# A change to a kernel

A Trainium2 kernel in Tile. Each change is traced through the code before it is run; then its result is given, and at the end why.

## The inputs

From the reference program:

~~~python
D_MODEL = 1024
BATCH = 1
SEQ = 1024
DEPTH = 1
CHUNK = 64
HEAD_DIM = 64
M_HEADS = 4
R_HEADS = 6
W_HEADS = 6
M_WIDTH = M_HEADS * HEAD_DIM
R_WIDTH = R_HEADS * HEAD_DIM
W_WIDTH = W_HEADS * HEAD_DIM
MIX_WIDTH = M_WIDTH + R_WIDTH + W_WIDTH
CONV_WIDTH = 4
W_LORA = 64
A_LORA = 64
G_LORA = 128
D_FF = -(-8 * D_MODEL // (3 * 256)) * 256
M_COLS = 4 * M_WIDTH + 2 * M_HEADS
R_COLS = 4 * R_WIDTH
W_COLS = 3 * W_WIDTH + W_LORA + A_LORA + G_LORA
P_COLS = M_COLS + R_COLS + W_COLS
RMS_EPS = 1e-6
HEAD_LN_EPS = 1e-5
RWKV_LN_EPS = 64e-5
ROPE_BASE = 10000.0
M_INIT = -1e30
kernel_name = "hybrid_mlstm_retention_rwkv7_trunk"
_first_inputs = setup_inputs
_narrow_inputs = setup_inputs
~~~

The reference program's inputs, by name, type and shape:

~~~text
x: float32 [1, 1024, 1024]
w_in: float32 [1, 1024, 3976]
ln1_g: float32 [1, 1024]
ln2_g: float32 [1, 1024]
lnf_g: float32 [1024]
m_conv: float32 [1, 4, 512]
m_b_i: float32 [1, 4]
m_b_f: float32 [1, 4]
m_ln_g: float32 [1, 256]
rw_mu: float32 [1, 1408]
rw_w0: float32 [1, 384]
rw_w_up: float32 [1, 64, 384]
rw_a0: float32 [1, 384]
rw_a_up: float32 [1, 64, 384]
rw_g_up: float32 [1, 128, 384]
rw_k_k: float32 [1, 384]
rw_k_a: float32 [1, 384]
rw_r_k: float32 [1, 384]
rw_ln_g: float32 [1, 384]
rw_ln_b: float32 [1, 384]
w_out: float32 [1, 1024, 1024]
w_gate: float32 [1, 1024, 2816]
w_up: float32 [1, 1024, 2816]
w_down: float32 [1, 2816, 1024]
~~~

## The kernel

This version passes the check below. Parts that the changes do not touch are left out, as marked.

~~~python
import math
from contextlib import ExitStack
from itertools import islice
import numpy as np
import concourse.bass as bass
import concourse.tile as tile
from concourse import mybir
from concourse._compat import with_exitstack
F32 = mybir.dt.float32
F32R = mybir.dt.float32r
AF = mybir.ActivationFunctionType
ALU = mybir.AluOpType
AX = mybir.AxisListType
PSUM = bass.MemoryType.PSUM
DRAM = bass.MemoryType.DRAM
P = 128
T = 1024
D = 1024
HF = 512
KT = 8
DH = 64
NC64 = 16
D_FF = 2816
FT = D_FF // P
# ... lines 25 to 27 left out
VEC = {}
# ... lines 29 to 36 left out
CST = {}
# ... lines 38 to 46 left out
def trunk_kernel(ctx: ExitStack, tc: tile.TileContext, a: dict, out: bass.AP):
    nc = tc.nc
    V, S, G, PE, SY = nc.vector, nc.scalar, nc.gpsimd, nc.tensor, nc.sync
    const = ctx.enter_context(tc.tile_pool(name="const", bufs=1))
    act = ctx.enter_context(tc.tile_pool(name="act", bufs=4))
    dram = ctx.enter_context(tc.tile_pool(name="dram", bufs=1, space=DRAM))
    WRAW, WHL = 3, 4
# ... lines 54 to 58 left out
    def acc_tile():
        return ps_a.tile([P, HF], F32, name="acc", tag="acc")
    def misc_tile():
        return ps_m.tile([P, HF], F32, name="misc", tag="misc")
    def chain_tile():
        return ps_c.tile([P, HF], F32, name="chain", tag="chain")
    vec = const.tile([P, NVEC], F32, name="vec")
    SY.dma_start(out=vec, in_=a["vec"])
    def vc(name, i=0):
        lo = VEC[name][0] + i
        return vec[:, lo:lo + 1]
    def cc(name):
        lo, hi = CST[name]
        return cst[:, lo:hi]
    def split_hi(hi, src, scale=1.0):
        S.activation(hi, src, AF.Copy, scale=scale)
    def split_lo(lo, src, hi, eng=None):
        (eng or V).tensor_tensor(lo, src, hi.bitcast(F32), ALU.subtract)
    def w_tile(k, n, name, dtype, bufs):
        return wp.tile([P, 528], dtype, name=name, tag=name, bufs=bufs)[:, 0:k * n].rearrange("p (k c) -> p k c", k=k)
    def w_part(src):
        raw = w_tile(*src.shape[1:], "wraw", F32, WRAW)
        SY.dma_start(out=raw, in_=src)
        return raw
    def w_split(raw, eng=None):
        hi, lo = (w_tile(*raw.shape[1:], n, F32R, WHL) for n in ("whi", "wlo"))
        split_hi(hi, raw)
        split_lo(lo, raw, hi, eng)
        return [(hi[:, j, :], lo[:, j, :]) for j in range(hi.shape[1])]
    def split_parts(parts, eng=None):
        return [w for p in parts for w in w_split(p, eng)]
    def load_w(src, eng=None):
        return split_parts([w_part(src[:, k:k + 4]) for k in (0, 4)], eng)
    def three(ps, w, xh, xl, ks=range(KT)):
        for k in ks:
            hi, lo = w[k]
            PE.matmul(ps, lhsT=hi, rhs=xh[:, k, :], start=(k == 0), stop=False)
            PE.matmul(ps, lhsT=hi, rhs=xl[:, k, :], start=False, stop=False)
            PE.matmul(ps, lhsT=lo, rhs=xh[:, k, :], start=False, stop=(k == KT - 1))
    clock, events = [0.0], {}
    def signal(name, after=0.0):
        events[name] = clock[0] + after
    def weave(gens, sharing):
        live = [[0.0, None, g] for g in gens + sharing]
        holder = None
        while live:
            ready = [math.inf if (holder and s is not holder and s[2] in sharing) else
# ... lines 106 to 120 left out
    QUARTERS = (range(0, 2), range(2, 4), range(4, 6), range(6, 8))
    PART = 6 * 0.214
    def rms_stats(pool, acc, ntt, tag, dst):
        ps = misc_tile()
        for t in range(ntt):
            for j, s in enumerate(acc):
                PE.matmul(ps[:, t:t + 1], lhsT=s[:, t * P:(t + 1) * P], rhs=ones1, start=(j == 0), stop=(j == len(acc) - 1))
        ms = pool.tile([P, KT], F32, name="ms", tag=f"ms{tag}")
        V.tensor_scalar(ms[:, :ntt], ps[:, :ntt], 1.0 / D, RMS_EPS, ALU.mult, ALU.add)
        G.tensor_tensor(dst[:, :ntt], ms[:, :ntt], neghalf[:, :ntt], ALU.pow)
    def rms_expand(ps, rstd, t0, n):
        for t in range(n):
            PE.matmul(ps[:, t * P:(t + 1) * P], lhsT=rstd[:, t0 + t:t0 + t + 1].broadcast_to([P, P]),
                      rhs=ident, start=True, stop=True)
    two = (0, 1)
# ... lines 136 to 148 left out
    big = ctx.enter_context(tc.tile_pool(name="big", bufs=2))
    ph1 = ctx.enter_context(ExitStack())
    sb = ph1.enter_context(tc.tile_pool(name="sb", bufs=1, reuse_waits="tile"))
    at = ph1.enter_context(tc.tile_pool(name="at", bufs=1, reuse_waits="tile"))
# ... lines 153 to 164 left out
    def etmp(n=HF, name="e"):
        return ev.tile([P, 516], F32, name=name, tag="ev")[:, 0:n]
    xh, xl = zip(*([act.tile([P, KT, HF], F32R, name="act", tag="act") for _ in two] for _ in two))
    raw = [big.tile([P, KT, HF], F32, name="x_raw", tag="E") for _ in two]
    cst = const.tile([P, NCST], F32, name="cst")
    def load_x(h, k, n=2):
        SY.dma_start(out=raw[h][:, k:k + n], in_=a["xT"][:, k:k + n, h * HF:(h + 1) * HF])
# ... lines 172 to 174 left out
    first = [[w_part(a["w_cm"][0][:, 0:4])]]
# ... lines 176 to 180 left out
    SY.dma_start(out=cst, in_=a["cst"])
    first += [w_cm(2), [sb.tile([P, KT, P], F32, name="first_w", tag="kb")]]
    SY.dma_start(out=first[2][0], in_=a["w_cm"][5])
# ... lines 184 to 201 left out
    SY.dma_start(out=up, in_=a["wa_up"])
    sums = [[tmp(name="sqa") for _ in two] for _ in two]
    def split_x(h, k):
        xt, hi = raw[h][:, k, :], xh[h][:, k, :]
        S.activation(hi, xt, AF.Copy, scale=vc("ln1_g", k))
        V.scalar_tensor_tensor(xl[h][:, k, :], in0=xt, scalar=vc("ln1_g", k), in1=hi.bitcast(F32),
                               op0=ALU.mult, op1=ALU.subtract)
    def square_x(h, k):
        xt, acc = raw[h][:, k, :], sums[h][k % 2]
        sq = tmp(name="sq") if k > 1 else acc
# ... lines 212 to 226 left out
    def scale_x():
# ... lines 228 to 230 left out
        ps = misc_tile()
        rms_expand(ps, rstd, 4 * h, 4)
        S.copy(out=RS[:, h * HF:(h + 1) * HF], in_=ps)
# ... lines 234 to 242 left out
    first[0] = first[0][0] + first[0][1]
    first[1] = split_parts(first[1])
# ... lines 245 to 248 left out
    first[2] = [(w_hi[:, k, :], w_lo[:, k, :]) for k in range(KT)]
    def proj(*tiles, ws=None, between=iter(())):
        ws = ws or [load_w(a["w_cm"][idx], V) for idx, _ in tiles]
        for h in range(2):
            for (idx, done), w in zip(tiles, ws):
                ps = acc_tile()
# ... lines 255 to 287 left out
    def rwkv_proj():
        rp = lambda: tmp((P, HF + 1), "rp")
        tiles = [shift_mix(0, rp, lambda: sb.tile([P, HF], F32, name="wa", tag="wa", bufs=2), take_wa)]
        for i in range(3):
            if i:
                yield f"taken{i - 1}"
            for n, j in (("r", 2), ("k", 5), ("v", 8)):
                def take(h, m, n=n, i=i):
                    rkv[n, i, h] = m
                    if n == "v":
                        signal(f"rkv{i}{h}", 1.5)
# ... lines 299 to 314 left out
    def rwkv_half(i, h, r, k, v):
        ch = slice(i * P, (i + 1) * P)
        pa = misc_tile()
        PE.matmul(pa, lhsT=up[64:128, ch], rhs=wa[h][64:128, :], start=True, stop=True)
        th = tmp(name="th")
        S.activation(th, pa, AF.Tanh, scale=0.5, bias=ha0[:, i:i + 1])
        kk = tmp(name="kk")
        S.activation(kk, k, AF.Copy, scale=vc("k_k", i))
# ... lines 323 to 331 left out
        S.activation(t1, th, AF.Identity, scale=hka[:, i:i + 1], bias=oka[:, i:i + 1])
        V.tensor_tensor(k, k, t1, ALU.mult)
        V.scalar_tensor_tensor(t1, in0=r, scalar=vc("r_k", i), in1=k, op0=ALU.mult, op1=ALU.mult)
        pb = misc_tile()
        PE.matmul(pb, lhsT=cc("bones"), rhs=t1, start=True, stop=True)
        V.tensor_tensor(t1, pb, v, ALU.mult)
        S.activation(t1, t1, AF.Identity, bias=vc("ln_b", i))
        SY.dma_start(out=add_dram[h][i], in_=t1)
        X = sb.tile([P, 8, 2, 64], F32, name="X", tag="X", bufs=2)
# ... lines 341 to 344 left out
        S.copy(out=X[64:128, 1::2, 0, :], in_=p4[64:128, :, 0, :])
        S.copy(out=X[0:64, 0::2, 1, :], in_=p4[0:64, :, 1, :])
        S.copy(out=X[64:128, 0::2, 0, :], in_=p4[0:64, :, 0, :])
        S.copy(out=X[0:64, 1::2, 1, :], in_=p4[64:128, :, 1, :])
        pw = misc_tile()
        PE.matmul(pw, lhsT=up[0:64, ch], rhs=wa[h][0:64, :], start=True, stop=True)
        cs = tmp(name="cs")
        S.activation(cs, pw, AF.Tanh, scale=0.5, bias=hw0[:, i:i + 1])
# ... lines 353 to 359 left out
        S.activation(ek, cs, AF.Exp, scale=EDEC)
# ... lines 361 to 372 left out
        E = big.tile([P, 8, 2, 256], F32, name="E", tag="E")
# ... lines 374 to 420 left out
    def rwkv_inverse():
        for i in range(3):
            for h in range(2):
                yield f"ab{i}{h}"
                E, ab_d = hv_E[i, h]
# ... lines 426 to 474 left out
    def rwkv_chain_pair(i):
        st = None
        for h in range(2):
            yield f"inv{i}{h}"
            yield f"prep{i}{h}"
            E, X, dl = (hv[i, h][n] for n in ("E", "X", "dl"))
            for c in range(8):
# ... lines 482 to 488 left out
                first, last = h == 0 and c == 0, h == 1 and c == 7
                if first:
                    st = sb.tile([P, 64], F32, name="st", tag="st", bufs=2)
# ... lines 492 to 512 left out
                    nst = sb.tile([P, 64], F32, name="st", tag="st", bufs=2)
# ... lines 514 to 525 left out
                if not last:
                    st = nst
# ... lines 528 to 534 left out
    def rwkv_out():
        yield "gate"
        for i in range(3):
            for h in range(2):
                yield f"prep{i}{h}"
                for b in range(2):
# ... lines 541 to 543 left out
                    add, ga = gate(), gate()
                    SY.dma_start(out=add, in_=add_dram[h][i][:, sl])
                    SY.dma_start(out=ga, in_=gate_dram[h][3 + i][:, sl])
                    G.tensor_tensor(add, add, ga, ALU.mult)
# ... lines 548 to 553 left out
                    pt = misc_tile()[:, 0:256]
# ... lines 555 to 560 left out
                    V.tensor_tensor(gl, gl, add, ALU.add)
                    if i < 2:
                        SY.dma_start(out=yw_dram[h][i][:, sl], in_=gl)
                    else:
                        yh, yl = yT[h]
                        split_hi(yh[:, 7, sl], gl)
                        split_lo(yl[:, 7, sl], gl, yh[:, 7, sl])
                    yield 0.9, 0.0
    def rwkv_gate():
        gup = a_tile("gup")
        SY.dma_start(out=gup, in_=a["g_up"])
        def take(h, s):
            S.activation(s, s, AF.Tanh, scale=0.5)
            V.tensor_scalar(s, s, 0.5, 0.5, ALU.mult, ALU.add)
            for i in range(3):
                pg = misc_tile()
                PE.matmul(pg, lhsT=gup[:, i * P:(i + 1) * P], rhs=s, start=True, stop=True)
                for w in range(2):
                    g = etmp(name="g")
                    S.activation(g, pg, AF.Copy, scale=1.0 if w else vc("ln_g", i))
                    SY.dma_start(out=gate_dram[h][3 * w + i], in_=g)
        yield from proj(shift_mix(1, lambda: etmp(HF + 1, "gp"), lambda: etmp(name="sgl"), take))
        signal("gate", 5.0)
        yield 5.0, 0.0
    def mlstm_proj(j):
        carry = sb.tile([P, 3], F32, name="carry3", tag="carry3", bufs=2)
        def conv(h, ps):
            p = etmp(HF + 3, "mp")
            if h == 0:
                G.memset(p[:, 0:3], 0.0)
            else:
                G.tensor_copy(p[:, 0:3], carry)
            evict(ps, h, p[:, 3:HF + 3])
            if h == 0:
                G.tensor_copy(carry, p[:, HF:HF + 3])
            cv = etmp(name="cv")
            S.activation(cv, p[:, 3:HF + 3], AF.Copy, scale=vc("conv", 4 * j + 3))
            for w in range(3):
                V.scalar_tensor_tensor(cv, in0=p[:, w:w + HF], scalar=vc("conv", 4 * j + w), in1=cv,
                                       op0=ALU.mult, op1=ALU.add)
            th = etmp(name="mth")
            S.activation(th, cv, AF.Tanh, scale=0.5)
            V.tensor_scalar(th, th, 0.5, 0.5, ALU.mult, ALU.add)
# ... lines 604 to 606 left out
    def tok_proj(g, ts=range(KT)):
        n = 264 if g == 0 else 256
        vh = {0: (0, 4), 5: (0, 4), 6: (0, 2)}.get(g)
        gc = {1: slice(0, 256), 6: slice(128, 256), 7: slice(0, 256)}.get(g)
        nv = vh[1] if vh else 0
        w = []
        for part in [w_part(a[f"w_tm{g}"][:, k:k + 2]) for k in range(0, KT, 2)]:
            if nv:
                heads = part[:, :, 0:64 * nv].rearrange("p k (h d) -> p k h d", d=64)
                mean = sb.tile([P, 2, nv], F32, name="wmean", tag="wmean", bufs=2)
                V.tensor_reduce(mean, heads, AX.X, ALU.add)
                V.tensor_scalar(mean, mean, 1.0 / 64, None, ALU.mult)
                G.tensor_tensor(heads, heads, mean.unsqueeze(3).broadcast_to([P, 2, nv, 64]), ALU.subtract)
            w += w_split(part, V)
        for t in ts:
            ps = acc_tile()
            o = ps[:, 0:n]
# ... lines 624 to 630 left out
            vt = etmp(256, "vt")
            if g == 0:
                S.activation(vt, o[:, 0:256], AF.Copy, scale=rstd[:, t:t + 1])
                S.activation(GT[:, :, t, :], o[:, 256:264].rearrange("p (w h) -> p w h", h=4), AF.Copy, scale=rstd[:, t:t + 1])
            elif g in (2, 3, 4):
                v4, o4 = (z.rearrange("p (h x d) -> p h x d", x=2, d=32) for z in (vt, o))
                cs = rot[:, t, :].rearrange("p (w x d) -> p w x d", w=2, x=2)
                b4 = etmp(256, "vb").rearrange("p (h x d) -> p h x d", x=2, d=32)
# ... lines 639 to 644 left out
                G.tensor_tensor(v4, v4, b4, ALU.add)
            elif vh:
# ... lines 647 to 650 left out
            if gc:
                S.activation(vt[:, gc], o[:, gc], AF.Tanh, scale=rhalf[:, t:t + 1])
                G.tensor_scalar(vt[:, gc], vt[:, gc], 0.5, 0.5, ALU.mult, ALU.add)
# ... lines 654 to 660 left out
    def a_tile(name, n=384, parts=P):
        return at.tile([P, 384], F32, name=name, tag="a", bufs=11)[0:parts, 0:n]
    rot = at.tile([P, KT, P], F32, name="rot", tag="rot")
    SY.dma_start(out=rot, in_=a["rot"])
    def mlstm_gates():
        lanes = [a_tile("gl", parts=32).rearrange("p (n t) -> p n t", n=3) for _ in two]
        ones, gi, gf, t0, t1, gg = (lanes[n // 3][:, n % 3] for n in range(6))
        G.memset(ones, 1.0)
        pt = misc_tile()
        for w in range(2):
            PE.transpose(out=pt[0:32, w * P:(w + 1) * P], in_=GT[:, w].rearrange("p c h -> p (c h)"), identity=ident)
        V.tensor_scalar(gi, pt[0:32, 0:P], vc("b_i")[0:32], None, ALU.add)
        V.tensor_scalar(gf, pt[0:32, P:2 * P], vc("b_f")[0:32], None, ALU.add)
        V.scalar_tensor_tensor(t0, in0=gf, scalar=-1.0, in1=gf, op0=ALU.mult, op1=ALU.min)
        S.activation(t0, t0, AF.Exp)
        S.activation(t0, t0, AF.Ln, bias=1.0)
        V.scalar_tensor_tensor(t0, in0=gf, scalar=0.0, in1=t0, op0=ALU.min, op1=ALU.subtract)
        V.tensor_tensor_scan(gf, data0=ones, data1=t0, initial=0.0, op0=ALU.mult, op1=ALU.add)
        V.tensor_tensor(gg, gi, gf, ALU.subtract)
        V.tensor_tensor_scan(t1, data0=ones, data1=gg, initial=M_INIT, op0=ALU.mult, op1=ALU.max)
        bl_d = dram.tile([2, 32], F32, name="bl_d", tag="bl_d")
        SY.dma_start(out=bl_d[0].unsqueeze(1), in_=t1[:, P - 1:P])
        SY.dma_start(out=bl_d[1].unsqueeze(1), in_=gf[:, P - 1:P])
# ... lines 684 to 687 left out
        G.memset(mp[:, 0:1], M_INIT)
        V.tensor_tensor_scan(mp[:, 1:9], data0=m2[:, 0], data1=m2[:, 1], initial=M_INIT, op0=ALU.max, op1=ALU.add)
        mp_d = dram.tile([32], F32, name="mp_d", tag="mp_d")
        SY.dma_start(out=mp_d.rearrange("(c h) -> h c", h=4), in_=mp[:, 0:8])
        mpl = at.tile([32, 1], F32, name="mpl", tag="mpl")
        SY.dma_start(out=mpl, in_=mp_d.unsqueeze(1))
# ... lines 694 to 696 left out
        g_d = dram.tile([32, P], F32, name="g_d", tag="g_d")
        SY.dma_start(out=g_d, in_=t1)
        V.tensor_tensor(gf, gf, t1, ALU.add)
        S.activation(gf, gf, AF.Exp, scale=-1.0)
        S.activation(gi, t1, AF.Exp, scale=-1.0, bias=mpl)
        S.activation(t0, gg, AF.Exp, bias=ng)
        V.tensor_scalar(t0, t0, 0.125, None, ALU.mult)
        dec = at.tile([32, 1], F32, name="dec", tag="dec")
        S.activation(dec, mpl, AF.Exp, bias=ng)
        d_d = dram.tile([32], F32, name="d_d", tag="d_d")
        SY.dma_start(out=d_d.unsqueeze(1), in_=dec)
# ... lines 708 to 712 left out
        pt = misc_tile()
        for w, z in enumerate((gg, gf, gi, t0)):
            PE.transpose(out=pt[:, w * 32:(w + 1) * 32], in_=z, identity=ident[0:32, 0:32])
        S.copy(out=tok, in_=pt[:, 0:P].rearrange("p (w c h) -> p w c h", w=4, c=8))
        mg.update(g_d=g_d, decr=decr, gs=tok[:, 0], emr=tok[:, 1], iw=tok[:, 2], sw=tok[:, 3])
    CS, RR = {}, {}
    def head_norm(y, n, eps, sq, gate):
        S.activation(sq, y, AF.Square)
        var = sb.tile([P, 8], F32, name="var", tag="var", bufs=2)[:, 0:n]
        V.tensor_reduce(var, sq, AX.X, ALU.add)
        norm_factor(y, var, n, eps)
        G.tensor_tensor(y, y, gate, ALU.mult)
    def norm_factor(y, var, n, eps):
        V.tensor_scalar(var, var, 1.0 / 64, eps, ALU.mult, ALU.add)
        G.tensor_tensor(var, var, neghalf[:, 0:n], ALU.pow)
        G.tensor_tensor(y, y, var.unsqueeze(2).broadcast_to([P, n, 64]), ALU.mult)
    def chunk_of(c):
        return c // 4, slice((c % 4) * P, (c % 4) * P + P)
    def mlstm_load(c):
        h2, sl = chunk_of(c)
        qT, kT = (a_tile("mq", 256).rearrange("p (k t) -> p k t", k=2) for _ in two)
# ... lines 734 to 736 left out
        G.memset(MV[:, :, 64:65], 1.0)
        SY.dma_start(out=MV[:, :, 0:64], in_=v_dram[h2][sl, 0:256].rearrange("p (h d) -> p h d", d=64))
        ws = []
        for q in range(2):
            w = a_tile("w", 256).rearrange("p (h t) -> p h t", h=2)
            SY.dma_start(out=w, in_=mg["g_d"][4 * c + q:4 * c + 4:2, :].unsqueeze(0).broadcast_to([P, 2, P]))
            G.tensor_tensor(w, w, cc("causal").unsqueeze(1).broadcast_to([P, 2, P]), ALU.add)
            for p in range(2):
                hd = 2 * p + q
                S.activation(w[:, p, :], w[:, p, :], AF.Exp, scale=-1.0, bias=mg["gs"][:, c, hd:hd + 1])
            ws.append(w)
        return qT, kT, MV, ws
    def mlstm_chunk(c, qT, kT, MV, ws):
        h2, sl = chunk_of(c)
        og = a_tile("og", 256)
        SY.dma_start(out=og, in_=v_dram[h2][sl, 256:512])
        hh = a_tile("hh", 260).rearrange("p (h d) -> p h d", h=4)
        for q in range(2):
            rows = rows_of(q)
            pss = misc_tile()
            for p in range(2):
                PE.matmul(pss[:, p * P:(p + 1) * P], lhsT=kT[rows, p, :], rhs=qT[rows, p, :], start=True, stop=True)
            V.scalar_tensor_tensor(ws[q], in0=pss[:, 0:256].rearrange("p (a b) -> p a b", a=2), scalar=0.125, in1=ws[q],
                                   op0=ALU.mult, op1=ALU.mult)
            po = misc_tile()
            p4 = po[:, 0:260].rearrange("p (w a e) -> p w a e", w=2, a=2)
            for p in range(2):
                PE.matmul(p4[:, 0, p, :], lhsT=ws[q][:, p, :], rhs=MV[:, 2 * p + q, :], start=True, stop=True)
# ... lines 765 to 767 left out
            if c:
                V.tensor_tensor(dst, p4[:, 1], mg["iw"][:, c, q::2].unsqueeze(2).broadcast_to([P, 2, 65]), ALU.mult)
                V.tensor_tensor(dst, dst, p4[:, 0], ALU.add)
            else:
                V.tensor_copy(dst, p4[:, 0])
        if c < KT - 1:
            pk = misc_tile()
            for p in range(2):
                PE.transpose(out=pk[:, p * P:(p + 1) * P], in_=kT[:, p, :], identity=ident)
            ks = a_tile("mks", 256).rearrange("p (h d) -> p h d", d=64)
            V.tensor_tensor(ks, pk[:, 0:256].rearrange("p (h d) -> p h d", d=64),
                            mg["sw"][:, c, :].unsqueeze(2).broadcast_to([P, 4, 64]), ALU.mult)
            pc = misc_tile()
            p3 = pc[:, 0:130].rearrange("p (a e) -> p a e", a=2)
            for p in range(2):
                for q in range(2):
                    PE.matmul(p3[rows_of(q), p, :], lhsT=ks[:, 2 * p + q, :], rhs=MV[:, 2 * p + q, :], start=True, stop=True)
            nw = at.tile([P, 2, 65], F32, name="CS", tag="CS", bufs=2)
            if c == 0:
                S.copy(out=nw, in_=p3)
            else:
                for p in range(2):
                    V.scalar_tensor_tensor(nw[:, p, :], in0=CS["t"][:, p, :], scalar=mg["decr"][:, c, p:p + 1],
                                           in1=p3[:, p, :], op0=ALU.mult, op1=ALU.add)
            CS["t"] = nw
        return hh, og
    def mlstm_finish(c, hh, og):
        h2, sl = chunk_of(c)
        y = hh[:, :, 0:64]
        dn = at.tile([P, 4], F32, name="dn", tag="dn", bufs=2)
        V.scalar_tensor_tensor(dn, in0=hh[:, :, 64], scalar=-1.0, in1=hh[:, :, 64], op0=ALU.mult, op1=ALU.max)
# ... lines 799 to 802 left out
        SY.dma_start(out=ym_dram[h2][sl].rearrange("p (h d) -> p h d", d=64), in_=y)
    def ret_load(c):
        h2, sl = chunk_of(c)
        tiles = []
        for w in range(3):
            z = a_tile("rqkv"[0] + "qkv"[w])
            SY.dma_start(out=z, in_=v_dram[h2][sl, 512 + 384 * w:896 + 384 * w])
            tiles.append(z)
        return tiles
    def ret_chunk(c, qt, kt, RV):
        h2, sl = chunk_of(c)
        qkT = []
        for z in (qt, kt):
            pk = misc_tile()
# ... lines 817 to 819 left out
            S.copy(out=zT, in_=pk[:, 0:384].rearrange("p (k t) -> p k t", k=3))
            qkT.append(zT)
        qT, kT = qkT
        y = a_tile("ry").rearrange("p (h d) -> p h d", d=64)
        for q in range(2):
            rows = rows_of(q)
            pss = misc_tile()
# ... lines 827 to 831 left out
            po = misc_tile()
# ... lines 833 to 839 left out
        if c < KT - 1:
            pr = misc_tile()
            p3 = pr[:, 0:192].rearrange("p (a e) -> p a e", a=3)
            for p in range(3):
                for q in range(2):
                    hd = slice((2 * p + q) * 64, (2 * p + q) * 64 + 64)
                    PE.matmul(p3[rows_of(q), p, :], lhsT=kt[:, hd], rhs=RV[:, hd], start=True, stop=True)
            nw = at.tile([P, 3, 64], F32, name="RR", tag="RR", bufs=2)
            if c:
                V.tensor_tensor(nw, p3, RR["t"], ALU.add)
# ... lines 850 to 854 left out
    def ret_finish(c, y):
        h2, sl = chunk_of(c)
        rg = a_tile("rg").rearrange("p (h d) -> p h d", d=64)
        SY.dma_start(out=rg, in_=v_dram[h2][sl, 1664:2048].rearrange("p (h d) -> p h d", d=64))
        head_norm(y, 6, 1e-5, a_tile("ysq").rearrange("p (h d) -> p h d", d=64), rg)
    def ret_store(c, y):
        h2, sl = chunk_of(c)
        yh, yl = yT[h2]
        pt = misc_tile()
        for p in range(3):
            PE.transpose(out=pt[:, p * P:(p + 1) * P], in_=y[:, 2 * p:2 * p + 2, :].rearrange("p h d -> p (h d)"), identity=ident)
# ... lines 866 to 872 stand in the diff
            yield f"mlstm{h}"
            yield f"proj{h}"
            yh, yl = yT[h]
            for t in range(0, 4, 2):
                ym = tmp((P, 2, 256), "ym")
                SY.dma_start(out=ym, in_=ym_dram[h][t * P:(t + 2) * P].rearrange("(t p) c -> p t c", p=P))
                yield 0.0, 4.0
                for k in range(2):
                    pt = misc_tile()[:, 0:256]
                    for j in range(2):
                        PE.transpose(out=pt[:, j * P:(j + 1) * P], in_=ym[:, j, k * P:(k + 1) * P], identity=ident)
                    sl = slice(t * P, (t + 2) * P)
                    S.activation(yh[:, k, sl], pt, AF.Copy, scale=vc("m_ln_g", k))
                    V.scalar_tensor_tensor(yl[:, k, sl], in0=pt, scalar=vc("m_ln_g", k), in1=yh[:, k, sl].bitcast(F32),
                                           op0=ALU.mult, op1=ALU.subtract)
                yield 0.4, MIX
            for i in range(2):
# ... lines 890 to 892 left out
                split_hi(yh[:, 5 + i], yw)
                split_lo(yl[:, 5 + i], yw, yh[:, 5 + i])
            yield f"out{9 + 2 * h}"
            yield f"ret{h}"
            signal(f"normed{h}", 2.0)
    def out_proj():
        nonlocal norm2
        for h in range(2):
            yield f"normed{h}"
            yh, yl = yT[h]
            x = big.tile([P, KT, HF], F32, name=f"x2_{h}", tag="E")
# ... lines 904 to 909 stand in the diff
                for ks in QUARTERS:
                    three(ps, w, yh, yl, ks)
# ... lines 912 to 924 stand in the diff
        rs = const.tile([P, 4], F32, name=f"rs{h}", tag=f"rs{h}")
        rms_stats(const, [sqa], 4, f"b{h}", rs)
        yield
        yield
        pr = misc_tile()
        rms_expand(pr, rs, 0, 4)
        hh_ = act.tile([P, KT, HF], F32R, name="act", tag="act")
        hl_ = act.tile([P, KT, HF], F32R, name="act", tag="act")
# ... lines 933 to 940 stand in the diff
                yield
    def fillers():
        yield from rwkv_gate()
        yield from tok_proj(0)
        for j in range(4):
            yield from mlstm_proj(j)
        mlstm_gates()
        yield from tok_proj(1)
        signal("qkv_m", 5.0)
        for g in range(2, 5):
            yield from tok_proj(g)
        for h in range(2):
# ... lines 953 to 956 left out
            yT.append([act.tile([P, KT, HF], F32R, name="act", tag="act") for _ in two])
            signal(f"proj{h}", 5.0)
    def attention():
        mlstm = ("mlstm", 2.6, mlstm_load, mlstm_chunk, mlstm_finish, None)
        ret = ("ret", 4.0, ret_load, ret_chunk, ret_finish, ret_store)
        for (name, cost, load, chunk, finish, store), start, ts in (
            (mlstm, "qkv_m", range(KT)), (ret, "qkv_r0", range(4)), (ret, "qkv_r1", range(4, KT)),
        ):
            yield start
            args, before = load(ts.start), None
            yield 0.0, 6.0
            for t in ts:
                y = chunk(t, *args)
                if t < ts.stop - 1:
                    args = load(t + 1)
                yield cost, ATT
                if store and before:
                    yield f"proj{t // 4}"
                    store(t - 1, *before)
                    yield 0.4, 0.0
                finish(t, *y)
                yield 0.0, NORM
                before = y
                if t % 4 == 3:
                    if store:
                        yield 0.0, ATT
                        store(t, *y)
                        yield 0.4, 0.0
                    before = None
                    signal(f"{name}{t // 4}", 3.0)
    weave([rwkv_chain(), rwkv_inverse(), rwkv_prep(), rwkv_out(), norms(), attention()],
# ... lines 988 to 999 stand in the diff
            rms_expand(pr, rs, 0, n // P)
# ... lines 1001 to 1069 stand in the diff
    def put(name, val):
        lo, hi = CST[name]
        c[:, lo:hi] = np.asarray(val, f).reshape(P, hi - lo)
    p = np.arange(P)
    put("ident", np.eye(P))
    put("bones", (p[:, None] // 64) == (p[None, :] // 64))
    put("ind", (p[:, None] // 64) == np.arange(2)[None, :])
    t = np.arange(64)
    put("mask_k", (p[:, None] % 64) < t[None, :])
    put("mask_r", (p[:, None] % 64) <= t[None, :])
    put("reset", np.broadcast_to((np.arange(128) % 64 != 0)[None, :], (P, P)))
    put("center", np.eye(P) - ((p[:, None] // 64) == (p[None, :] // 64)) / 64.0)
    put("causal", np.where(p[:, None] <= p[None, :], 0.0, 1e30))
    lg = np.log(1.0 - 2.0 ** (-5.0 - np.arange(6, dtype=np.float64)))
    put("qdec", np.exp((p[:, None] + 1.0) * lg[None, :]))
    put("kdec", np.exp(-(p[:, None] + 1.0) * lg[None, :]) * 0.125)
    put("cdec", np.exp(128.0 * lg)[2 * np.arange(3)[None, :] + p[:, None] // 64])
    theta = (1.0 / (f(10000.0) ** np.linspace(0.0, 1.0, 32, dtype=f))).astype(f)
    ang = np.arange(T, dtype=f)[:, None] * theta[None, :]
    cos, sin = np.cos(ang).astype(f), np.sin(ang).astype(f)
    rot = np.concatenate([cos, cos, -sin, sin], axis=1).reshape(KT, P, P).transpose(1, 0, 2)
    return c, np.ascontiguousarray(rot, f)
def _layout(inp):
    g = {k: np.asarray(v) for k, v in inp.items()}
    ar = {}
    ar["xT"] = np.ascontiguousarray(g["x"][0].T.reshape(KT, P, T).transpose(1, 0, 2))
    w = g["w_in"][0]
    def tiles(cols):
        return w[:, cols].reshape(KT, P, -1).transpose(1, 0, 2)
    mo, ro, wo = 0, 1032, 2568
    cm = [range(wo + 1152, wo + 1280), range(wo + 1280, wo + 1408)]
    cm += [range(wo + i * P, wo + (i + 1) * P) for i in range(9)]
    cm += [range(mo + i * P, mo + (i + 1) * P) for i in range(4)]
    ar["w_cm"] = np.ascontiguousarray(np.stack([tiles(np.array(c)) for c in cm]))
    tm = np.concatenate([np.arange(512, 768), np.arange(1024, 1032), np.arange(768, 1024), np.arange(ro, ro + 1536)])
    for i in range(8):
        cols = tm[0:264] if i == 0 else tm[8 + 256 * i:264 + 256 * i]
        ar[f"w_tm{i}"] = np.ascontiguousarray(tiles(cols))
    ar["wa_up"] = np.ascontiguousarray(np.concatenate([g["rw_w_up"][0], g["rw_a_up"][0]], axis=0))
    ar["g_up"] = np.ascontiguousarray(g["rw_g_up"][0])
# ... lines 1110 to 1116 stand in the diff
        vec[:, lo:hi] = val
    col = lambda v: v.reshape(-1, P).T
    put("ln1_g", col(g["ln1_g"][0]))
    put("ln2_g", col(g["ln2_g"][0]))
    put("lnf_g", col(g["lnf_g"]))
    mu = g["rw_mu"][0]
    put("mu", col(np.concatenate([mu[1152:1408], mu[:1152]])))
    for n, s in (("w0", "rw_w0"), ("a0", "rw_a0"), ("k_k", "rw_k_k"), ("k_a", "rw_k_a"), ("r_k", "rw_r_k"),
                 ("ln_g", "rw_ln_g"), ("ln_b", "rw_ln_b"), ("m_ln_g", "m_ln_g")):
        put(n, col(g[s][0]))
    put("conv", g["m_conv"][0].reshape(4, 4, P).transpose(2, 1, 0).reshape(P, 16))
    vec[0:32, VEC["b_i"][0]] = np.tile(g["m_b_i"][0], 8)
    vec[0:32, VEC["b_f"][0]] = np.tile(g["m_b_f"][0], 8)
    ar["vec"] = vec
    ar["cst"], ar["rot"] = _constants()
    return ar
def kernel(**inputs):
    import concourse.bacc as _bacc
    from concourse.bass_utils import run_bass_kernel_spmd as _run
    ar = _layout(inputs)
    nc = _bacc.Bacc("TRN2", target_bir_lowering=False, num_devices=1)
    arrays, aps = {}, {}
    for name, v in ar.items():
# ... lines 1140 to 1145 left out
    return np.ascontiguousarray(r.results[0]["out_T"].T)[None]
~~~

## The check

Each version is built for the chip and then run in the instruction-level simulator with its race detector on. The run must end, and the outputs must be finite and agree with the reference within bounds. A version can fail by a data race, a semaphore race, a deadlock, NaN or inf, wrong values, a read of memory that it has not written, or a refusal by the build. The simulator fills memory that was never written with NaN and refuses most reads of bytes that still belong to an earlier tile. Tile gives a tile its slot at its first write; tiles of one tag take their slots in the order in which the code first writes them, while other ready work may be reordered; a deadlock over slots is found when the kernel is built. The race detector takes semaphore waits and drains, with what follows from them, as order. Queue order serves between TensorE's matmuls and transposes, except in the row-tile case below; on another engine it does not order a compute instruction's write after an earlier compute instruction's read, whatever the distance. It also counts as data races, when nothing orders them, two engines on one PSUM bank and 32-partition quadrant, reads included; two matmuls from different row tiles of one tiling mode into one bank and quadrant; and two Pool instructions in which different Q7 cores both read or both write the same 16 partitions, the cores being counted from each operand's start partition. A wait on an engine's compute instruction covers its earlier compute instructions. Most reads of SBUF or PSUM bytes last written under another tensor's name are refused, padding included.

## Change 1, to the kernel above

~~~diff
--- before.py
+++ after.py
@@ -866,7 +866,8 @@
         p3 = pt[:, 0:384].rearrange("p (k t) -> p k t", k=3)
         split_hi(yh[:, 2:5, sl], p3)
         split_lo(yl[:, 2:5, sl], p3, yh[:, 2:5, sl])
-    yT, x2, h2h, h2l = [], [], [], []
+    yT, x2, sqa2, h2h, h2l = [], [], [], [], []
+    x2_dram = [dram.tile([KT, P, HF], F32, name=f"x2_dram{h}", tag=f"x2_dram{h}") for h in two]
     norm2 = iter(())
     def norms():
         for h in range(2):
@@ -904,6 +905,7 @@
             x2.append(x)
             SY.dma_start(out=x, in_=a["xT"][:, :, h * HF:(h + 1) * HF])
             sqa = etmp(name="sqa2")
+            sqa2.append(sqa)
             for d in range(KT):
                 w = load_w(a["w_out"][d])
                 ps = acc_tile()
@@ -912,13 +914,14 @@
                     next(norm2, None)
                     yield (PART, 0.0, True) if ks.stop < KT else (PART, 0.0)
                 V.tensor_tensor(x[:, d, :], x[:, d, :], ps, ALU.add)
+                SY.dma_start(out=x2_dram[h][d], in_=x[:, d, :])
                 if d == 0:
                     S.activation(sqa, x[:, d, :], AF.Square)
                 else:
                     sq = etmp(name="sq2")
                     S.activation(sq, x[:, d, :], AF.Square)
                     G.tensor_tensor(sqa, sqa, sq, ALU.add)
-            norm2 = second_norm(h, sqa)
+            norm2 = second_norm(h, sqa) if h == 0 else iter(())
     def second_norm(h, sqa):
         yield
         yield
@@ -933,8 +936,8 @@
         h2h.append(hh_)
         h2l.append(hl_)
         for k in range(KT):
-            z = etmp(name="h2t")
-            V.scalar_tensor_tensor(z, in0=x2[h][:, k, :], scalar=vc("ln2_g", k), in1=pr, op0=ALU.mult, op1=ALU.mult)
+            z = x2[h][:, k, :]
+            V.scalar_tensor_tensor(z, in0=z, scalar=vc("ln2_g", k), in1=pr, op0=ALU.mult, op1=ALU.mult)
             split_hi(hh_[:, k, :], z)
             split_lo(hl_[:, k, :], z, hh_[:, k, :])
             if k % 2:
@@ -988,12 +991,193 @@
           [rwkv_proj(), fillers(), out_proj()])
     ph1.close()
     with ExitStack() as ph3:
-        sb = ph3.enter_context(tc.tile_pool(name="sb3", bufs=2, reuse_waits="tile"))
-        GRP = 2
+        sb = ph3.enter_context(tc.tile_pool(name="sb3", bufs=1, reuse_waits="tile"))
+        act2 = ph3.enter_context(tc.tile_pool(name="act2", bufs=3, reuse_waits="tile"))
+        NPRE, AHEAD = 2, 3
+        op = {}
+        def act2_tile():
+            return act2.tile([P, KT, HF], F32R, name="act2", tag="act2")
+        def token_operands():
+            op.update({1: (h2h[0][:, 0:4], h2l[0][:, 0:4]), 2: (h2h[0][:, 4:8], h2l[0][:, 4:8])})
+            z0, z1 = x2
+            yield
+            yield
+            rs = const.tile([P, 4], F32, name="rs1", tag="rs1")
+            rms_stats(const, [sqa2[1]], 4, "b1", rs)
+            yield
+            yield
+            pr = misc_tile()
+            rms_expand(pr, rs, 0, 4)
+            hi1, lo1 = (act.tile([P, KT, HF], F32R, name="act", tag="act") for _ in two)
+            t23h, t23l, t4 = (act2_tile() for _ in range(3))
+            op.update({5: (hi1[:, 0:4], lo1[:, 0:4]), 3: (hi1[:, 4:8], lo1[:, 4:8]), 6: (t23h[:, 0:4], t23l[:, 0:4]),
+                       7: (t23h[:, 4:8], t23l[:, 4:8]), 4: (t4[:, 0:4], t4[:, 4:8])})
+            pairs = [slice(0, 2), slice(2, 4)]
+            up4 = lambda s: slice(s.start + 4, s.stop + 4)
+            def scale(ks):
+                for k in range(ks.start, ks.stop):
+                    V.scalar_tensor_tensor(z1[:, k, :], in0=z1[:, k, :], scalar=vc("ln2_g", k), in1=pr, op0=ALU.mult, op1=ALU.mult)
+            def split(n, ks, src):
+                hi, lo = op[n]
+                split_hi(hi[:, ks, :], src)
+                split_lo(lo[:, ks, :], src, hi[:, ks, :])
+            for ks in pairs:
+                scale(ks)
+                V.tensor_tensor(z0[:, ks, :], z1[:, ks, :], z0[:, ks, :], ALU.subtract)
+                split(5, ks, z0[:, ks, :])
+                yield
+            for ks in pairs:
+                scale(up4(ks))
+                split(3, ks, z1[:, up4(ks), :])
+                yield
+            for ks in pairs:
+                V.tensor_tensor(z0[:, ks, :], z1[:, up4(ks), :], z0[:, ks, :], ALU.subtract)
+                split(6, ks, z0[:, ks, :])
+                yield
+            for ks in pairs:
+                V.tensor_tensor(z1[:, ks, :], z1[:, up4(ks), :], z1[:, ks, :], ALU.subtract)
+                split(7, ks, z1[:, ks, :])
+                yield
+            for ks in pairs:
+                V.tensor_tensor(z0[:, up4(ks), :], z0[:, ks, :], z0[:, up4(ks), :], ALU.subtract)
+                split(4, ks, z0[:, up4(ks), :])
+                yield
+        def product(ps, n, w, start, stop, between=iter(())):
+            hi_x, lo_x = op[n]
+            for k in range(4):
+                hi, lo = w[k]
+                PE.matmul(ps, lhsT=hi, rhs=hi_x[:, k, :], start=(start and k == 0), stop=False, skip_group_check=True)
+                PE.matmul(ps, lhsT=hi, rhs=lo_x[:, k, :], start=False, stop=False, skip_group_check=True)
+                PE.matmul(ps, lhsT=lo, rhs=hi_x[:, k, :], start=False, stop=(stop and k == 3), skip_group_check=True)
+                if k % 2:
+                    next(between, None)
+        def store(h, f, t):
+            SY.dma_start(out=a_dram[h][:, f, :], in_=t)
+        a_dram = [dram.tile([P, FT, HF], F32, name=f"a_dram{h}", tag=f"a_dram{h}") for h in two]
+        steps = token_operands()
+        next(steps)
+        pre = {}
+        raws = (a["w_gate"], a["w_up"])
+        for j in range(NPRE):
+            ws = [load_w(raw[2 * j]) for raw in raws]
+            ps = []
+            for m in two:
+                ps.append(acc_tile())
+                product(ps[m], 1, ws[m][0:4], True, True, steps)
+                pre[j, m] = sb.tile([P, HF], F32, name="pre", tag="pre", bufs=2 * NPRE)
+                S.copy(out=pre[j, m], in_=ps[m])
+            g = etmp(name="g11")
+            for m in two:
+                product(ps[m], 2, ws[m][4:8], False, True, steps)
+                if m == 0:
+                    S.activation(g, ps[m], AF.Silu)
+                else:
+                    V.tensor_tensor(g, g, ps[m], ALU.mult)
+                    store(0, 2 * j, g)
+        def wino(j, m):
+            raw = {}
+            def load():
+                r = sb.tile([P, 4, HF], F32, name="rg", tag="rg", bufs=2)
+                for i in two:
+                    SY.dma_start(out=r[:, 2 * i:2 * i + 2, :], in_=raws[m][2 * j + i].rearrange("p (z k) c -> p z (k c)", z=2))
+                raw.update({11: r[:, 0, :], 12: r[:, 1, :], 21: r[:, 2, :], 22: r[:, 3, :]})
+            def split(z):
+                return w_split(z.rearrange("p (k c) -> p k c", k=4))
+            def prep(n):
+                if n == first:
+                    load()
+                a11, a12, a21, a22 = (raw[z] for z in (11, 12, 21, 22))
+                if n == 5:
+                    s1 = raw["s1"] = etmp(name="s1")
+                    G.tensor_tensor(s1, a21, a22, ALU.add)
+                    G.tensor_tensor(a21, a11, a21, ALU.subtract)
+                    w = split(s1)
+                    G.tensor_tensor(a11, s1, a11, ALU.subtract)
+                    if first == 5:
+                        G.tensor_tensor(a12, a12, a11, ALU.subtract)
+                    return w
+                if n == 2:
+                    w = split(a12)
+                    G.tensor_tensor(a12, a12, a11, ALU.subtract)
+                    return w
+                return split({1: a11, 3: a12, 6: a11, 7: a21, 4: a22}[n])
+            first = 5 if j < NPRE else 1
+            order = [n for n in (1, 5, 2, 3, 6, 7, 4) if j >= NPRE or n not in (1, 2)]
+            st = state.setdefault(j, {})
+            def finish(t, z, h, i):
+                if m == 0:
+                    S.activation(t, z, AF.Silu)
+                else:
+                    g = st["g", h, i]
+                    (G if (h, i) == (1, 1) else V).tensor_tensor(g, g, z, ALU.mult)
+                    store(h, 2 * j + i, g)
+            def mult(n, w):
+                if n == order[0]:
+                    if m == 0:
+                        st["work"] = big.tile([P, KT, HF], F32, name="work", tag="E")
+                    t = [st["work"][:, 4 * m + z, :] for z in range(4)]
+                    st[m] = dict(zip(("s1", "s5", "v", "w"), t))
+                    st[m]["p"] = {}
+                    if j < NPRE:
+                        st[m]["s1"] = pre[j, m]
+                e = st[m]
+                p = e["p"]
+                if n == 1:
+                    p["A"] = acc_tile()
+                elif n == 5:
+                    p["F"] = acc_tile()
+                elif n in (6, 7, 4):
+                    p[n] = misc_tile()
+                ps = {1: "A", 2: "A", 5: "F", 3: "F"}.get(n, n)
+                ps = p[ps]
+                product(ps, n, w, n not in (2, 3), True, steps)
+                if n == 1:
+                    S.copy(out=e["s1"], in_=ps)
+                elif n == 5:
+                    S.copy(out=e["s5"], in_=ps)
+                elif n == 6:
+                    V.tensor_tensor(e["v"], e["s1"], ps, ALU.add)
+                    if j >= NPRE:
+                        if m == 0:
+                            st["g", 0, 0] = e["s1"]
+                        finish(e["s1"], p["A"], 0, 0)
+                elif n == 7:
+                    V.tensor_tensor(e["w"], e["v"], ps, ALU.add)
+                    V.tensor_tensor(e["v"], e["v"], p["F"], ALU.add)
+                    if m == 0:
+                        st["g", 1, 0] = e["v"]
+                    finish(e["v"], e["v"], 1, 0)
+                    G.tensor_tensor(e["s5"], e["w"], e["s5"], ALU.add)
+                    if m == 0:
+                        st["g", 1, 1] = e["s5"]
+                    finish(e["s5"], e["s5"], 1, 1)
+                elif n == 4:
+                    V.tensor_tensor(e["w"], e["w"], ps, ALU.subtract)
+                    if m == 0:
+                        st["g", 0, 1] = e["w"]
+                    finish(e["w"], e["w"], 0, 1)
+            return [(lambda n=n: prep(n), lambda w, n=n: mult(n, w)) for n in order]
+        GROUPS = (slice(0, 8), slice(8, 16), slice(16, FT))
+        ah = {}
+        def take(h, g):
+            gs = GROUPS[g]
+            new = act2_tile if g == 2 else (lambda: act.tile([P, KT, HF], F32R, name="act", tag="act"))
+            hi, lo = new(), new()
+            for f in range(gs.start, gs.stop, 4):
+                n = min(4, gs.stop - f)
+                r = sb.tile([P, 4, HF], F32, name="rg", tag="rg", bufs=2)
+                SY.dma_start(out=r[:, 0:n, :], in_=a_dram[h][:, f:f + n, :])
+                for z in range(0, n, 2):
+                    o = f - gs.start + z
+                    split_hi(hi[:, o:o + 2, :], r[:, z:z + 2, :])
+                    split_lo(lo[:, o:o + 2, :], r[:, z:z + 2, :], hi[:, o:o + 2, :])
+                    for y in range(o, o + 2):
+                        ah[h, gs.start + y] = hi[:, y, :], lo[:, y, :]
+        x3 = {}
         def final(h, sl, sqa):
             n = sl.stop - sl.start
             yield
-            rs = sb.tile([P, 4], F32, name="rsc", tag="rsc")
+            rs = sb.tile([P, 4], F32, name="rsc", tag="rsc", bufs=2)
             rms_stats(sb, [sqa], n // P, "c", rs)
             yield
             pr = misc_tile()
@@ -1001,69 +1185,74 @@
             yield
             for d in range(KT):
                 o = wp.tile([P, 528], F32, name="o", tag=("whi", "wlo")[d % 2], bufs=WHL)[:, 0:n]
-                V.scalar_tensor_tensor(o, in0=x2[h][:, d, sl], scalar=vc("lnf_g", d), in1=pr[:, 0:n], op0=ALU.mult, op1=ALU.mult)
+                V.scalar_tensor_tensor(o, in0=x3[h][:, d, sl], scalar=vc("lnf_g", d), in1=pr[:, 0:n], op0=ALU.mult, op1=ALU.mult)
                 SY.dma_start(out=out[d * P:(d + 1) * P, h * HF + sl.start:h * HF + sl.stop], in_=o)
                 if d % 2:
                     yield
-        def gate_up(h, wg, wu, a_h, a_l, between=iter(())):
-            pg, pu = acc_tile(), misc_tile()
-            for ps, w in ((pg, wg), (pu, wu)):
-                for ks in QUARTERS:
-                    three(ps, w, h2h[h], h2l[h], ks)
-                    next(between, None)
-            t = etmp(name="ft")
-            S.activation(t, pg, AF.Silu)
-            V.tensor_tensor(t, t, pu, ALU.mult)
-            split_hi(a_h[:, h, :], t)
-            split_lo(a_l[:, h, :], t, a_h[:, h, :])
-        def down(h, sl, group, sqa=None, between=iter(())):
-            n = sl.stop - sl.start
+        sqa3 = {}
+        def down(h, d, sl):
+            box = {}
+            def mult(f0, w):
+                if f0 == 0:
+                    box["ps"] = chain_tile()
+                ps = box["ps"][:, 0:sl.stop - sl.start]
+                for z, (hi, lo) in enumerate(w):
+                    f = f0 + z
+                    hi_a, lo_a = ah[h, f]
+                    PE.matmul(ps, lhsT=hi, rhs=hi_a[:, sl], start=(f == 0), stop=False)
+                    PE.matmul(ps, lhsT=hi, rhs=lo_a[:, sl], start=False, stop=False)
+                    PE.matmul(ps, lhsT=lo, rhs=hi_a[:, sl], start=False, stop=(f == FT - 1))
+                    if z % 2:
+                        next(ends[0], None)
+                if h == 0 and d == KT - 1 and f0 + 4 in (8, 16, 24):
+                    take(1, f0 // 8)
+                if f0 + 4 < FT:
+                    return
+                x = x3[h][:, d, sl]
+                V.tensor_tensor(x, x, ps, ALU.add)
+                if d == 0:
+                    sqa3[h] = sb.tile([P, HF], F32, name="sqa3", tag="pre", bufs=2 * NPRE)
+                sqa = sqa3[h][:, sl]
+                sq = etmp(sl.stop - sl.start, "sq3") if d else sqa
+                S.activation(sq, x, AF.Square)
+                if d:
+                    V.tensor_tensor(sqa, sqa, sq, ALU.add)
+                if d == KT - 1:
+                    for _ in ends[0]:
+                        pass
+                    ends[0] = final(h, sl, sqa)
+            return [(lambda f=f: w_split(w_part(a["w_down"][d][:, f:min(f + 4, FT)])), lambda w, f=f: mult(f, w))
+                    for f in range(0, FT, 4)]
+        ends = [iter(())]
+        state = {}
+        items = []
+        for j in range(FT // 2):
+            for m in two:
+                items += wino(j, m)
+        last = len(items)
+        every = slice(0, HF)
+        for h in two:
             for d in range(KT):
-                ps = (chain_tile, acc_tile)[sqa is not None and d % 2]()[:, 0:n]
-                for g, (a_h, a_l, d_h, d_l) in enumerate(group):
-                    PE.matmul(ps, lhsT=d_h[:, d, :], rhs=a_h[:, h, sl], start=(g == 0), stop=False)
-                    PE.matmul(ps, lhsT=d_h[:, d, :], rhs=a_l[:, h, sl], start=False, stop=False)
-                    PE.matmul(ps, lhsT=d_l[:, d, :], rhs=a_h[:, h, sl], start=False, stop=(g == GRP - 1))
-                x = x2[h][:, d, sl]
-                V.tensor_tensor(x, x, ps, ALU.add)
-                if sqa is not None:
-                    sq = etmp(n, "sq3") if d else sqa
-                    S.activation(sq, x, AF.Square)
-                    if d:
-                        (V if h and (sl.start == 0 or d % 2) else G).tensor_tensor(sqa, sqa, sq, ALU.add)
-                next(between, None)
-        every, done = slice(0, HF), norm2
-        for f0 in range(0, FT, GRP):
-            last = f0 + GRP == FT
-            group = []
-            for f in range(f0, f0 + GRP):
-                wg = load_w(a["w_gate"][f])
-                wu = load_w(a["w_up"][f])
-                a_h = sb.tile([P, 2, HF], F32R, name="a_h", tag="a_h", bufs=4)
-                a_l = sb.tile([P, 2, HF], F32R, name="a_l", tag="a_l", bufs=4)
-                d_h = sb.tile([P, KT, P], F32R, name="d_h", tag="d_h", bufs=3)
-                d_l = sb.tile([P, KT, P], F32R, name="d_l", tag="d_l", bufs=3)
-                group.append((a_h, a_l, d_h, d_l))
-                gate_up(0, wg, wu, a_h, a_l, done)
-                d_raw = sb.tile([P, KT, P], F32, name="d_raw", tag="d_raw")
-                SY.dma_start(out=d_raw, in_=a["w_down"][f])
-                split_hi(d_h, d_raw)
-                split_lo(d_l, d_raw, d_h)
-                if f == FT - 1:
-                    sqa = sb.tile([P, HF], F32, name="sqa3", tag="sqa3")
-                    down(0, every, group, sqa)
-                    done = final(0, every, sqa)
-                gate_up(1, wg, wu, a_h, a_l, done)
-            if not last:
-                for h in range(2):
-                    down(h, every, group)
-        for sl in (slice(0, 256), slice(256, HF)):
-            sqa = sb.tile([P, HF], F32, name="sqa3", tag="sqa3")[:, 0:256]
-            down(1, sl, group, sqa, islice(done, 3))
-            before, done = done, final(1, sl, sqa)
-        for p in (islice(done, 2), before, done):
-            for _ in p:
-                pass
+                parts = [every] if h == 0 or d < KT - 1 else [slice(0, 256), slice(256, HF)]
+                for sl in parts:
+                    items += down(h, d, sl)
+        ready = []
+        for i in range(len(items) + AHEAD):
+            if i < len(items):
+                ready.append(items[i][0]())
+            i -= AHEAD
+            if i < 0:
+                continue
+            items[i][1](ready[i])
+            ready[i] = None
+            if i in (last - 5, last - 4, last - 1):
+                take(0, {last - 5: 0, last - 4: 1, last - 1: 2}[i])
+            if i == last - 1:
+                for h in two:
+                    x3[h] = big.tile([P, KT, HF], F32, name="x3", tag="E")
+                    SY.dma_start(out=x3[h], in_=x2_dram[h].rearrange("k p t -> p k t"))
+        for _ in ends[0]:
+            pass
 def _constants():
     f = np.float32
     c = np.zeros((P, NCST), f)
@@ -1110,7 +1299,7 @@
     ar["w_out"] = np.ascontiguousarray(g["w_out"][0].reshape(KT, P, KT, P).transpose(2, 1, 0, 3))
     for n in ("w_gate", "w_up"):
         ar[n] = np.ascontiguousarray(g[n][0].reshape(KT, P, FT, P).transpose(2, 1, 0, 3))
-    ar["w_down"] = np.ascontiguousarray(g["w_down"][0].reshape(FT, P, KT, P))
+    ar["w_down"] = np.ascontiguousarray(g["w_down"][0].reshape(FT, P, KT, P).transpose(2, 1, 0, 3))
     vec = np.zeros((P, NVEC), np.float32)
     def put(name, val):
         lo, hi = VEC[name]
~~~

### Trace

1. Hunks in order.
- `sqa2` list, and `x2_dram`: two DRAM tiles [8,128,512].
- `out_proj` appends `sqa` (tag `ev`), writes each x row to `x2_dram`, and makes `second_norm` only for h=0.
- `second_norm` scales `x2[h]` in place.
- Phase 3: `sb3` at bufs=1, new pool `act2` (3 x 16 KiB), `token_operands`, `product`, a pre-loop, `wino`, `take`, `down`, and one item loop with AHEAD 3. Tags include `rg`, `pre`, `rsc`, `E`, `act`, `act2`, `whi`, `wlo`, acc, misc and chain.
- `final` reads `x3`, and `w_down` is relaid as [d,p,f,c].

2. Is the residual saved before it is overwritten? `V.tensor_tensor(x[:, d, :], x[:, d, :], ps, ALU.add)` precedes `SY.dma_start(out=x2_dram[h][d], in_=x[:, d, :])`. The in-place scaling comes later in program order and overlaps the DMA's source, so Tile makes it wait. All eight rows are written before `x3[h]` loads them through "k p t -> p k t", which gives [128,8,512]. This agrees.

3. Does `second_norm(0)` finish? The printed part has four leading yields and one yield per odd k, so 8. The h=1 projection calls `next(norm2, None)` 4 times for each of 8 d, so 32. It finishes, and x2[0] is then the scaled operand z0.

4. Do the `token_operands` steps finish before anything needs them? Yields: 2 + 2 + 5x2 = 14, so 15 nexts. One is called up front. Each pre-loop product gives 2 (k=1, 3), with 4 products per j, so 16 over j=0,1. The total of 17 is at least 15.
- `sqa2[1]` is read at the third next, inside the first product and before any `g11` tile is drawn from tag `ev`.
- `pr` lives from next 5 to next 8, with no other misc tile in the pre-loop.
- The pre-loop reads only op 1 and op 2, which the first next sets from `h2h[0]`. Every other operand is written before the items begin.

5. Algebra, with token halves as B columns. z0 holds B11, B21 and z1 holds B12, B22.
- op5 = z1-z0 = B12-B11 = T1. op3 = B22. op6 = B22-T1 = T2, overwriting z0[0:4]. op7 = B22-B12 = T3, after T1 was formed. op4 = T2-B21, where z0[4:8] is still B21.
- Weights: `raw` 11, 12 come from f=2j and 21, 22 from 2j+1. Prep 5: s1 = a21+a22, a21 becomes a11-a21 = S3, a11 becomes s1-a11 = S2. Prep 2 splits a12 and then makes S4 = a12-S2. For j<2 that subtraction stands in prep 5 instead. The order 1,5,2,3,6,7,4 splits a11 before it is overwritten.
- Outputs: A = P1+P2 = C11. v = P1+P6, w = v+P7, v+F = v+P5+P3 = C12, w+P5 = C22, w-P4 = C21. The stores are (0,2j), (1,2j), (1,2j+1), (0,2j+1). All signs match Winograd's form.

6. PSUM flags: does `start=False` after a stopped group accumulate? n=1 uses start at k=0 and sets the bank's bits. `S.copy(out=e["s1"], in_=ps)` leaves them alone, as the Trainium skill's PSUM page states. n=2 then adds. F starts its own full bank, [128,512] fp32 being 2 KiB, so its clear does not touch A. The copy's read and the next matmul write share one tensor, so Tile orders them. Is any VectorE operand pair all PSUM? No: each has at most one PSUM input. In `wino`, GpSimd touches only `raw`, `s1`, `w`, `s5` and `g`, all in SBUF. For (1,1), z is `e["s5"]`, which is SBUF.

7. Work tiles, first trip j=0, order 5,3,6,7,4. Both E slots held x2, whose last access is in the pre-loop, so `work` may take one. s1 is `pre[0,m]`, holding P1. C11 was stored by the pre-loop, and `if j >= NPRE` skips it. t[0] is never written and never read. Middle trip j=5: m=0 uses rows 0-3 and m=1 rows 4-7, and the g tiles remain in m=0's rows until m=1 multiplies them. Last trip j=10: f=20, 21. FT=22 is covered.

8. Does lookahead exceed the split slots? Item i is prepared before item i-3 multiplies, so four `whi` and four `wlo` are held, which equals WHL=4. In `final`, `o` also wants a `whi` slot while all four are held. It waits for item i-3's matmuls, some later in program order. Those matmuls need `ah` and their own weights, not `o`, so no cycle forms. The second `o` wants a `wlo` slot in the same way.

9. `act` slots at the end. last=item count. The final group's items are 1 at last-7, 5 at -6, 2 at -5, 3 at -4, 6 at -3, 7 at -2, 4 at -1. `take(0,0)` after n=2 gets h2h/h2l, whose last readers are products 1 and 2. `take(0,1)` after n=3 gets hi1/lo1, past products 5 and 3. `take(0,2)` after n=4 gets act2 slots past 6 and 7. For h=1, the takes come at d=7 after f0=4, 12, 20, each after that group's last h=0 matmul. The third needs t4's slot and one from h=0's group 2, both finished. Is `rg` a cycle at `take(0,0)`? Raw of (10,1) holds one slot until prep 4. The take's tiles can use the other in turn, and even a wait on prep 4 ends, since prep 4 needs only earlier products.

10. DRAM rows: `take(0,0)` reads f 0-7 (j 0-3), `take(0,1)` 8-15 (j 4-7), `take(0,2)` 16-21, after the final store (0,21) in mult 4. h=1 rows were stored at n=7. For group 2, f=20 gives n=2. Only 6 of 8 columns are written, and `ah` names just those six.

11. `down`: at f=20 `w_part` has shape [128,2,128], which `w_tile` accepts. start is at f=0, stop at f=21. `w_down[d][:, f]` is [ff, dcol], the same lhsT as before. `sqa3[1]` is made at d=0 in full width and sliced at d=7. `ends` is drained before each replacement and at the end, so all output rows of both halves are written.

12. Space. Old `sb3`: a_h 16, a_l 16, d_h 12, d_l 12, d_raw 8, sqa3 4 = 68 KiB. New: act2 48, rg 16, pre 8 = 72 KiB. The `rsc` and `ms` tiles are small. Growth is about 4 KiB. The `ev` count and the tags of `sb` are in lines left out, so the total cannot be formed. The acc bank count is also left out; two live acc tiles are needed.

13. Weighing: the algebra, slot orders and drained iterators agree. The riskiest new access is the reuse of the E slots by `work` over x2, closed by the 17 nexts against 15 in the pre-loop, with the residual reloaded from `x2_dram`. What remains is unseen space and the acc pool's size, plus slight added rounding. The forecast is a pass.

Verdict before the run: it passes the check (chance of passing: 83 in 100).

### Result

The version passed the check. It also gave the right result on a Trainium2 chip.

## Why change 1 passed

A near version produced NaN or inf:

~~~text
NonfiniteError: a_dram0_8561 has 65536 nan elements, 50%
~~~

From that version to this one:

~~~diff
--- before.py
+++ after.py
@@ -1246,6 +1246,6 @@
             items[i][1](ready[i])
             ready[i] = None
-            if i in (last - 5, last - 4, last - 2):
-                take(0, {last - 5: 0, last - 4: 1, last - 2: 2}[i])
+            if i in (last - 5, last - 4, last - 1):
+                take(0, {last - 5: 0, last - 4: 1, last - 1: 2}[i])
             if i == last - 1:
                 for h in two:
~~~

The place most easily broken is the third early read-back of `a_dram[0]`. Group 2 is `slice(16, FT)`, rows 16 to 21. For j=10, m=1 the items run 1, 5, 2, 3, 6, 7, 4 at `last - 7` to `last - 1`. Row (0, 21) is stored only when n=4 multiplies: `finish(e["w"], e["w"], 0, 1)`. The passing line fires `take(0, ...)` for group 2 at `last - 1`, after `items[i][1](ready[i])`, so Tile sees the store first and makes the load wait for it.

The near version fired it at `last - 2`, after n=7. Rows 16 to 20 were stored, row 21 was not. Its last piece, f=20 with n=2, reads `a_dram[h][:, f:f + n, :]`, 128 x 2 x 512 = 131072 elements. One missing row is 128 x 512 = 65536, exactly the message's "65536 nan elements, 50%" on `a_dram0`. The deciding rule comes from the check's text: memory never written holds NaN. Tile orders accesses as the code writes them, so a read placed before its write gets no wait on it.

Groups 0 and 1 need rows 0 to 15, complete after j=7, so `last - 5` and `last - 4` are safe; their limit is the `act` operands.

The trace in hindsight. Step 10 decided it: "after the final store (0,21) in mult 4", with step 9's item positions. Step 4 has one false phrase, "with no other misc tile in the pre-loop": `rms_stats` also calls `misc_tile()`, at the third next, inside the first pre-loop product. It precedes `pr`, so nothing depends on the phrase. Step 13 named the E-slot reuse as riskiest; the near run broke at the DRAM read that step 10 had closed. Step 12 rested on left-out lines for total space and acc banks; the pass shows that the build found room for both and that no slot deadlock arose. It also settles the added rounding within the check's bounds.

To carry over. When a kernel starts reloading a DRAM scratch tensor before its producer loop ends, list which work item stores each row, and check that each reload stands after the last store of the rows it reads.
